# A change to a kernel

A Trainium2 kernel in raw Bass. Each change is traced through the code before it is run; then its result is given, and at the end why.

## The inputs

From the reference program:

~~~python
D_MODEL = 1024
BATCH = 1
SEQ = 256
DEPTH = 1
DEC_BATCH = 8
DEC_SEQ = 1
PAST_LEN = 2048
PAGE_SIZE = 128
POOL_WIDTH = D_MODEL // 2
POOL_GROUPS = 4
POOL_GROUP_DIM = POOL_WIDTH // POOL_GROUPS
POOL_WINDOWS = (2, 4, 8, 16)
POOL_HIST = max(POOL_WINDOWS) - 1
MLSTM_WIDTH = D_MODEL - POOL_WIDTH
MLSTM_HEADS = 4
HEAD_DIM = MLSTM_WIDTH // MLSTM_HEADS
CHUNK = 128
MIX_WIDTH = POOL_WIDTH + MLSTM_WIDTH
IN_COLS = POOL_WIDTH + 4 * MLSTM_WIDTH + 2 * MLSTM_HEADS
N_EXPERTS = 32
TOP_K = 4
D_FF = D_MODEL
SWIGLU_ALPHA = 1.702
SWIGLU_LIMIT = 7.0
MOE_BLOCK = 128
PLE_DIM = 256
DN_ALPHA = (2 * DEPTH) ** 0.25
DN_BETA = (8 * DEPTH) ** -0.25
LN_EPS = 1e-5
F32 = jnp.float32
kernel_name = 'hybrid_pool_mlstm_moe_deepnorm_step'
_drawn_inputs = setup_inputs
def setup_inputs(seed: int = 0) -> dict:
    key = jax.random.key(seed)
    ks = jax.random.split(key, 27)
    def nrm(k, shape, s):
        return s * jax.random.normal(k, shape, F32)
    H, dh = MLSTM_HEADS, HEAD_DIM
    return {
        'x_prompt': nrm(ks[0], (BATCH, SEQ, D_MODEL), 1.0),
        'x_sample': nrm(ks[1], (DEC_BATCH, DEC_SEQ, D_MODEL), 1.0),
        'state_pool': nrm(ks[2], (DEPTH, DEC_BATCH, POOL_HIST, POOL_WIDTH), 1.0),
        'state_mlstm_C': nrm(ks[3], (DEPTH, DEC_BATCH, H, dh, dh), 0.1),
        'state_mlstm_n': nrm(ks[4], (DEPTH, DEC_BATCH, H, dh), 0.1),
        'state_mlstm_m': nrm(ks[5], (DEPTH, DEC_BATCH, H), 0.5),
        'p_prompt': nrm(ks[6], (DEPTH, BATCH, SEQ, PLE_DIM), 1.0),
        'p_sample': nrm(ks[7], (DEPTH, DEC_BATCH, DEC_SEQ, PLE_DIM), 1.0),
        'w_in': nrm(ks[8], (DEPTH, D_MODEL, IN_COLS), D_MODEL ** -0.5),
        'b_i': nrm(ks[9], (DEPTH, H), 0.1),
        'b_f': jax.random.uniform(ks[10], (DEPTH, H), F32, 3.0, 6.0),
        'w_pool': nrm(ks[11], (DEPTH, POOL_GROUPS, POOL_GROUP_DIM, POOL_GROUP_DIM), POOL_GROUP_DIM ** -0.5),
        'pool_scale': 1.0 + nrm(ks[12], (DEPTH, POOL_WIDTH), 0.1),
        'mh_g': 1.0 + nrm(ks[13], (DEPTH, MLSTM_WIDTH), 0.1),
        'w_out': nrm(ks[14], (DEPTH, MIX_WIDTH, D_MODEL), DN_BETA * MIX_WIDTH ** -0.5),
        'ln1_g': 1.0 + nrm(ks[15], (DEPTH, D_MODEL), 0.1),
        'ln1_b': nrm(ks[16], (DEPTH, D_MODEL), 0.02),
        'w_router': nrm(ks[17], (DEPTH, D_MODEL, N_EXPERTS), D_MODEL ** -0.5),
        'b_router': nrm(ks[18], (DEPTH, N_EXPERTS), 0.01),
        'w_mlp1': nrm(ks[19], (DEPTH, N_EXPERTS, D_MODEL, 2 * D_FF), D_MODEL ** -0.5),
        'b_mlp1': nrm(ks[20], (DEPTH, N_EXPERTS, 2 * D_FF), 0.02),
        'w_mlp2': nrm(ks[21], (DEPTH, N_EXPERTS, D_FF, D_MODEL), DN_BETA * D_FF ** -0.5),
        'b_mlp2': nrm(ks[22], (DEPTH, N_EXPERTS, D_MODEL), 0.02),
        'ln2_g': 1.0 + nrm(ks[23], (DEPTH, D_MODEL), 0.1),
        'ln2_b': nrm(ks[24], (DEPTH, D_MODEL), 0.02),
        'w_ple': nrm(ks[25], (DEPTH, PLE_DIM, D_MODEL), DN_BETA * PLE_DIM ** -0.5),
        'w_ple_gate': nrm(ks[26], (DEPTH, D_MODEL, D_MODEL), D_MODEL ** -0.5),
    }
def setup_inputs(seed=0):
    import zlib
    import numpy as np
    out = dict(_drawn_inputs(seed))
    spreads = {}
    factors = {'b_router': 3.347, 'b_mlp1': 8.0, 'b_mlp2': 6.29, 'ln2_b': 2.974}
    for name, (base, spread) in spreads.items():
        noise = np.random.default_rng([zlib.crc32(name.encode()), seed]).standard_normal(out[name].shape)
        drawn = base * np.exp(spread * noise) if base else spread * noise
        out[name] = __import__('jax').numpy.asarray(drawn.astype(out[name].dtype))
    for name, factor in factors.items():
        out[name] = (out[name] * factor).astype(out[name].dtype)
    return out
~~~

## The kernel

This version passes the check below. Parts that the changes do not touch are left out, as marked.

~~~python
from contextlib import ExitStack
import numpy as np
import concourse.bass as bass
from concourse import mybir
F32 = mybir.dt.float32
BF16 = mybir.dt.bfloat16
I32 = mybir.dt.int32
U32 = mybir.dt.uint32
ALU = mybir.AluOpType
ACT = mybir.ActivationFunctionType
AX = mybir.AxisListType
P = 128
D = 1024
KD = D // P
SEQ = 256
SAMPLES = 8
# ... lines 17 to 24 left out
EXPERTS = 32
# ... lines 26 to 28 left out
BLOCK = 64
PASSES = -(-TOK // BLOCK)
STEP = 4
TABLE = PASSES * EXPERTS + 2 * STEP
# ... lines 33 to 36 left out
ALPHA = 2.0 ** 0.25
EPS = 1e-5
# ... lines 39 to 44 stand in the diff
LAST_PAIRS = (2, 3)
COLUMNS_IN = (0, 512, 1024, 1536, 2048)
# ... lines 47 to 49 left out
C_ID, C_CAUSAL, C_BEFORE, C_ONES, C_SLOT = 0, 128, 256, 384, 512
C_EXP = C_SLOT + BLOCK
# ... lines 52 to 60 left out
C_END = C_PLACE + TABLE
# ... lines 62 to 83 left out
def build(nc, consts, x_prompt, x_sample, state_pool, state_C, state_n, state_m, p_prompt, p_sample,
# ... lines 85 to 88 left out
    with ExitStack() as ctx:
# ... lines 90 to 92 left out
        def sem(name):
            if name not in sems:
                sems[name] = ctx.enter_context(nc.semaphore(name))
            return sems[name]
        ctx.enter_context(nc.allow_non_contiguous_dma(reason="gate columns and small states"))
        ring = sb("ring", [P, SLOTS, SLOT])
        cst = sb("cst", [P, C_END])
# ... lines 100 to 121 left out
        bank = [ctx.enter_context(nc.psum_tensor(f"bank{b}", [P, 512], F32)) for b in range(8)]
# ... lines 123 to 129 left out
        logits_bank = {0: bank[4], 2: bank[0], 1: bank[1]}
        TURNED = {0: ((bank[6], 0), (bank[7], 0)), 2: ((bank[1], 256),), 1: ((bank[6], 0), (bank[7], 0))}
        ident = cst[:, C_ID:C_ID + P]
        ones = cst[:, C_ONES:C_ONES + P]
# ... lines 134 to 166 left out
        row_terms = cst[:, C_BEFORE:C_BEFORE + 2 * EXPERTS]
        stack4 = cst[:, C_BEFORE + 2 * EXPERTS:C_BEFORE + 3 * EXPERTS]
        before16 = sb("before16", [P, P], BF16)[:, :]
        ones16 = sb("ones16", [P, P], BF16)[:, :]
        mask = sb("mask", [P, 3, EXPERTS], BF16)[:, :, :]
# ... lines 172 to 183 left out
        row_mv = [stat[:, 30 + 2 * c:32 + 2 * c] for c in range(3)]
        row_rstd = [stat[:, 38 + c:39 + c] for c in range(3)]
        ln2_cols = small[:, 126:142].rearrange("p (s k) -> p s k", s=2)
        ln1_cols = small[:, 142:158].rearrange("p (s k) -> p s k", s=2)
        ln1_shift = [stat[:, 58 + c:59 + c] for c in range(3)]
# ... lines 189 to 205 left out
        def part(n):
            off[0] += n
            return moe[:, off[0] - n:off[0]]
        late.append(part(SLOT))
        pos_table = part(3 * TABLE).rearrange("p (c n) -> p c n", c=3)
        gate_table = part(3 * GTABLE).rearrange("p (c n) -> p c n", c=3)
        onehot = part(3 * BLOCK).rearrange("p (c s) -> p c s", c=3)
# ... lines 213 to 216 left out
        padded = part(3 * (EXPERTS + PADS)).rearrange("p (c e) -> p c e", c=3)
        logits = padded[:, :, 0:EXPERTS]
        others = part(EXPERTS + PADS)
        row_term = part(3 * EXPERTS).rearrange("p (c e) -> p c e", c=3)
        weight = part(3 * EXPERTS).rearrange("p (c e) -> p c e", c=3)
        top = part(3 * 8).rearrange("p (c k) -> p c k", c=3)
        peak = part(3)
# ... lines 224 to 231 stand in the diff
        glu = part(256)
        lin = part(256)
        sig = part(256)
        act_out = part(512)
# ... lines 236 to 250 left out
        sample_sum = hist_mix[:, 512:768]
# ... lines 252 to 254 left out
        far_row = place_parts[0:1, 0:3 * EXPERTS]
        extra = sb("extra", [P, 1], I32)
        wrout = sb("wrout", [P, KD, EXPERTS])
        x1T = xT
        total = xT[:, :, :].rearrange("p k n -> p (k n)")[:, 0:2 * D].rearrange("p (c d) -> p c d", c=2)
# ... lines 260 to 287 left out
            return ring[:, 10 + c, 0:D]
        def final(c, n):
# ... lines 290 to 297 stand in the diff
        GATE_BANKS = {0: (bank[5][:, :], bank[0][:, :]), 2: (bank[1][:, 0:256],),
                      1: (bank[5][:, :], bank[0][:, 0:256], bank[2][:, 0:256])}
# ... lines 300 to 305 left out
        before = [2 if s < 4 else 1 if s < 10 else 0 for s in range(SLOTS)]
        @block.sync
        def _(sp):
# ... lines 309 to 325 left out
            sp.dma_start(cst[:, C_ID + P:C_END], consts[:, C_ID + P:C_END]).then_inc(sem("cst_in"), 16)
# ... lines 327 to 348 left out
            sp.dma_start(wrout[:, :, :], w_router[0].rearrange("(k p) e -> p k e", p=P)).then_inc(sem("wrout_in"), 16)
# ... lines 350 to 474 left out
        def _(pe):
# ... lines 476 to 572 left out
            pe.matmul(bank[7][:, 28:32], ones[0:HEADS, :], ddiag, start=True, stop=True).then_inc(sem("gcol_ps"), 1)
# ... lines 574 to 577 left out
            def sample_rows(i):
# ... lines 579 to 583 left out
                pe.transpose(bank[6][0:STATES, i * HD:(i + 1) * HD], scol[:, i, :], ident).then_inc(sem("srow_ps"), 1)
# ... lines 585 to 604 left out
            pe.matmul(bank[6][:, 0:STATES], ones[0:STATES, :], sdiag, start=True, stop=True).then_inc(sem("sbc_ps"), 1)
# ... lines 606 to 636 left out
            pe.wait_ge(sem("wsum_ready"), 2)
            pe.matmul(bank[7][:, 0:2 * EXPERTS], ones, row_terms, start=True, stop=False)
# ... lines 639 to 645 stand in the diff
            def turn_quarter(quarter):
                pe.wait_ge(sem("rows_summed"), 5 + quarter)
                if quarter:
                    pe.wait_ge(sem("x1T_done"), 4)
# ... lines 650 to 662 left out
            def turn_rows(c, half, ready):
                n = CHUNKS[c][1]
                pe.wait_ge(sem("rows_summed"), ready)
# ... lines 666 to 672 left out
            def router(c, done):
                t0, n = CHUNKS[c]
                pe.wait_ge(sem("x1T_done"), done)
                for k in range(KD):
                    q = k % 4
# ... lines 678 to 688 stand in the diff
                c = ORDER[i]
                n = CHUNKS[c][1]
                pe.wait_ge(sem("part_done"), i + 1)
                pe.matmul(logits_bank[c][0:n, P:P + EXPERTS], LOGIT_PARTS[c], stack4, start=True, stop=True)\
# ... lines 693 to 702 left out
            pe.transpose(bank[7][0:STATES, 0:P], scq, ident).then_inc(sem("scq_ps"), 1)
# ... lines 704 to 711 left out
            pe.transpose(bank[3][0:HEADS, 0:P], CT[:, :, HD], ident).then_inc(sem("cfin_ps"), 1)
# ... lines 713 to 721 left out
            last.then_inc(sem("pT_ps"), 1)
# ... lines 723 to 734 left out
            pe.wait_ge(sem("wsum_ready"), 2)
            router(0, 2)
            turn_rows(2, 0, 3)
            logit_rows(0)
            router(2, 3)
# ... lines 740 to 749 stand in the diff
                                     early_wple[:, k, 512 * half:512 * half + 512], start=(k == 0), stop=(k == 1))
                if ks[-1] == 1:
                    last.then_inc(sem("ple_ps"), 1)
            def early_samples():
                for k in range(2):
                    for q in range(4):
                        last = pe.matmul(EMBED_BANKS[2][0][32 * q:32 * q + SAMPLES, 0:256], early_pT[:, k, P:P + SAMPLES],
                                         early_wple[:, k, 256 * q:256 * q + 256], start=(k == 0), stop=(k == 1))
# ... lines 758 to 765 stand in the diff
                m = CHUNKS[c][1]
                for h in range(2):
                    at = 512 * h + 256 * part_
# ... lines 769 to 800 stand in the diff
                        if c < 2:
                            where, rows_ = onehot[0:m, c, 0:BLOCK], xtok[0:m, c, 512 * h:512 * h + 512]
                        else:
                            where, rows_ = onehot16, sample_parts[:, 512 * h:512 * h + 512]
                        last = pe.matmul(bank[2][BLOCK * h:BLOCK * (h + 1), :], where, rows_, start=(c == 0), stop=(c == 2))
                last.then_inc(sem("gathered"), 1)
            def turn_places():
# ... lines 808 to 811 left out
                last.then_inc(sem("pos_ps"), 1)
# ... lines 813 to 832 left out
            def landed(u, i4, closing, opening):
# ... lines 834 to 837 left out
                elif closing == 2 and u // UNITS in LAST_PAIRS:
                    if u % 4 == 2:
                        seen = STEP * UNITS // SLOTS + sum(slot_of(v) == s for v in range(UNITS * LAST_PAIRS[0], u + 1))
                        pe.wait_ge(sem(f"slot{s}"), 16 * (before[s] + seen))
# ... lines 842 to 846 left out
            def first_columns(rows_, t, q):
                return rows_.rearrange("p (x t i) -> p t x i", t=2, i=8)[:, t, BLOCK * q:BLOCK * (q + 1), :]
            def first_bank(t, q):
                return bank[q][BLOCK * t:BLOCK * (t + 1), :].rearrange("p (x i) -> p x i", i=8)
# ... lines 851 to 856 stand in the diff
                        pe.matmul(first_bank(t, q), sel[:, j % 2, 0:BLOCK],
                                  first_columns(bias_parts[:, 0:2 * FF], t, q), start=True, stop=False)
# ... lines 859 to 863 left out
                for k in range(KD):
# ... lines 865 to 871 left out
                    elif closing == 1 and j == 0 and k == len(late):
# ... lines 873 to 879 stand in the diff
                        product(k, rows_, 1).then_inc(sem("units_used"), 1)
                    elif k == KD - 2:
# ... lines 882 to 886 left out
                    if opening and j == 0 and k == 2:
                        pe.wait_ge(sem("places_split"), 1)
                        spread_places(0)
                    if opening and j in (1, 2) and k in (1, 3):
# ... lines 891 to 904 stand in the diff
                            early_samples()
                if opening and j > 0:
                    pe.wait_ge(sem("ple_done"), j)
                if not final_one:
                    if j == 0:
                        pe.wait_ge(sem("sample_moved"), 7)
                    pe.wait_ge(sem("onehot_ready"), n * 3 + 6)
# ... lines 912 to 930 left out
                for k in range(8):
# ... lines 932 to 937 left out
                    for h in range(2):
                        last = pe.matmul(bank[4][BLOCK * h:BLOCK * (h + 1), :], aT[:, m, BLOCK * t:BLOCK * (t + 1)],
# ... lines 940 to 943 left out
            pe.wait_ge(sem("onehot_ready"), 3)
# ... lines 945 to 950 stand in the diff
            pe.wait_ge(sem("ln1_in"), 48)
            pe.wait_ge(sem("passes_ready"), 1)
            npass = pe.value_load(extra[0:1, 0:1], min_val=0, max_val=PASSES - 1) + 1
            for j in range(STEP):
                expert(j, j, opening=True)
# ... lines 956 to 966 left out
            last.then_inc(sem("pT_ps"), 1)
            pe.wait_ge(sem("out_done"), npass * EXPERTS + 1)
            done = npass * (3 * EXPERTS)
            pe.wait_ge(sem("comb_read"), done + 1)
# ... lines 971 to 1011 left out
            pe.wait_ge(sem("comb_read"), done + 3)
# ... lines 1013 to 1017 left out
            pe.wait_ge(sem("comb_read"), done + 4)
# ... lines 1019 to 1030 left out
        def _(dve):
            counts = {}
            def step(ins, name="dve_chain"):
                counts[name] = counts.get(name, 0) + 1
                ins.then_inc(sem(name), 1)
                dve.wait_ge(sem(name), counts[name])
            TT = dve.tensor_tensor
            TS = dve.tensor_scalar
            STT = dve.scalar_tensor_tensor
# ... lines 1040 to 1054 left out
            def more(ins, name="dve_chain"):
                counts[name] = counts.get(name, 0) + 1
                ins.then_inc(sem(name), 1)
# ... lines 1058 to 1180 left out
            dve.wait_ge(sem("dve_chain"), counts["dve_chain"])
# ... lines 1182 to 1186 left out
            def head(c, num, dsum):
# ... lines 1188 to 1194 left out
                dve.wait_ge(sem("dve_chain"), counts["dve_chain"])
                for h in range(HEADS):
                    more(dve.bn_aggr(h_mv[:, h, :], h_bn[:, h, :]), "h_mv_ready")
                dve.wait_ge(sem("h_mv_ready"), counts["h_mv_ready"])
# ... lines 1199 to 1221 left out
            dve.wait_ge(sem("dve_chain"), counts["dve_chain"])
# ... lines 1223 to 1226 left out
            dve.wait_ge(sem("dve_chain"), counts["dve_chain"])
# ... lines 1228 to 1233 left out
            dve.wait_ge(sem("dve_chain"), counts["dve_chain"])
# ... lines 1235 to 1262 left out
            def moments(c, name):
                n = CHUNKS[c][1]
                width = 24 if c == 1 else 12
                dve.wait_ge(sem("dve_chain"), counts["dve_chain"])
                more(dve.bn_aggr(row_mv[c][0:n, :], row_bn[c][0:n, 0:width]), name)
            def ln1_scale(i, c):
                n = CHUNKS[c][1]
                dve.wait_ge(sem("row_rstd"), i + 1)
# ... lines 1271 to 1276 stand in the diff
                half_stats(c, half, x)
            def residual_quarter(quarter):
                x = xtok[:, 1, 512 + 256 * quarter:768 + 256 * quarter]
                step(STT(x, x, ALPHA, bank[5][:, 256 * quarter:256 * quarter + 256], ALU.mult, ALU.add), "rows_summed")
# ... lines 1281 to 1296 stand in the diff
            def peak_of(i):
                c = ORDER[i]
                n = CHUNKS[c][1]
                more(TS(peak[0:n, c:c + 1], top[0:n, c, PADS:PADS + 1], -1.0, None, ALU.mult), "top_ready")
            def gates_of(i):
                c = ORDER[i]
                n = CHUNKS[c][1]
                dve.wait_ge(sem("top_exp"), i + 1)
# ... lines 1305 to 1311 stand in the diff
                residual(0, half, bank[half])
            moments(0, "row_mv")
# ... lines 1314 to 1320 stand in the diff
            step(STT(x, x, ALPHA, mix2, ALU.mult, ALU.add), "rows_summed")
            for half in range(2):
                half_stats(2, half, x[:, 512 * half:512 * half + 512])
            moments(2, "row_mv")
            dve.wait_ge(sem("mix_ps"), 4)
            residual(1, 0, bank[2])
# ... lines 1327 to 1332 stand in the diff
            for quarter in range(2):
                more(dve.bn_stats(row_bn[1][:, 12 + 6 * quarter:18 + 6 * quarter],
                                  xtok[:, 1, 512 + 256 * quarter:768 + 256 * quarter]))
# ... lines 1336 to 1344 stand in the diff
                TT(onehot[:, 0:2], cst[:, C_SLOT:C_SLOT + BLOCK].unsqueeze(1).to_broadcast([P, 2, BLOCK]),
                   pos_table[:, 0:2, bass.ds(n, 1)].to_broadcast([P, 2, BLOCK]), ALU.is_equal)\
                  .then_inc(sem("onehot_ready"), 1)
                TT(onehot16, cst[0:3 * 32, C_SLOT:C_SLOT + BLOCK],
                   pos_table[0:3 * 32, 2, bass.ds(n, 1)].to_broadcast([3 * 32, BLOCK]), ALU.is_equal)\
                  .then_inc(sem("onehot_ready"), 1)
                dve.tensor_copy(sel[:, parity, :], cst[0:3 * EXPERTS, bass.ds(n + C_SEL, 1)]
                                .to_broadcast([3 * EXPERTS, P])).then_inc(sem("onehot_ready"), 1)
            def hot_turned(n, parity):
                dve.wait_ge(sem("hotT_ps"), n + 1)
                TS(hotT[:, parity, :], bank[5][:, 0:TOK], cst[:, bass.ds(n + C_PLACE, 1)], None, ALU.is_equal)\
                  .then_inc(sem("hotT_done"), 1)
            def turned(n):
                dve.wait_ge(sem("xgT_ps"), n + 1)
                for k in range(KD):
                    q, h = k % 4, k // 4
                    TS(xgT[:, q, h, :], bank[6][:, :].rearrange("p (q h s) -> p q h s", q=4, h=2)[:, q, h, :],
                       ln1_rows_of_fours[:, 0, 4 * h + q:4 * h + q + 1], ln1_rows_of_fours[:, 1, 4 * h + q:4 * h + q + 1],
                       ALU.mult, ALU.add).then_inc(sem("xgT_done"), 1)
# ... lines 1364 to 1375 left out
            def expert(n, j, final_one=False):
# ... lines 1377 to 1389 left out
                for q in range(2):
# ... lines 1391 to 1396 left out
                    TS(glu, hb[:, 0, :], LIMIT, None, ALU.min).then_inc(sem("halves_ready"), 1)
                    TS(lin, hb[:, 1, :], LIMIT, -LIMIT, ALU.min, ALU.max).then_inc(sem("halves_ready"), 1)
                    dve.wait_ge(sem("halves_ready"), n * 4 + 2 * q + 2)
                    STT(lin, lin, 1.0, glu, ALU.add, ALU.mult).then_inc(sem("h_read"), 1)
# ... lines 1401 to 1408 left out
            dve.wait_ge(sem("dve_chain"), counts["dve_chain"])
            dve.engine_nop().then_inc(sem("h_read"), 1)
            dve.engine_nop().then_inc(sem("comb_read"), 1)
            more(dve.tensor_copy(places, first.unsqueeze(2).to_broadcast([P, 3, 2, EXPERTS])))
            step(dve.tensor_reduce(gsum[:, 0:1], bank[3][:, 3 * EXPERTS:4 * EXPERTS], AX.X, ALU.max))
            step(TS(idx4, cst[:, C_LIM:C_LIM + 4], gsum[:, 0:1], None, ALU.is_lt))
            step(dve.tensor_reduce(gsum[:, 1:2], idx4, AX.X, ALU.add))
            dve.wait_ge(sem("dve_chain"), counts["dve_chain"])
            step(dve.tensor_copy(extra[:, :], gsum[:, 1:2]), "passes_ready")
# ... lines 1418 to 1447 stand in the diff
            with dve.Fori(0, npass * EXPERTS - STEP, STEP) as n:
# ... lines 1449 to 1452 left out
            done = npass * (3 * EXPERTS)
# ... lines 1454 to 1460 left out
            def normalise(i, c):
                n = CHUNKS[c][1]
                dve.wait_ge(sem("row_rstd"), i + 4)
# ... lines 1464 to 1484 left out
            dve.wait_ge(sem("comb_ps"), done + 1)
# ... lines 1486 to 1488 left out
            dve.wait_ge(sem("comb_ps"), done + 2)
            accumulate(2, npass * EXPERTS, LAST_BANKS[2])
            dve.wait_ge(sem("comb_ps"), done + 3)
# ... lines 1492 to 1508 left out
        def _(act):
            act.dma_start(ident, consts[:, C_ID:C_ID + P]).then_inc(sem("x_in0"), 16)
# ... lines 1511 to 1529 left out
            act.copy(gate_parts, bank[6][:, 0:TOK]).then_inc(sem("gates_done"), 1)
            act.wait_ge(sem("gates_ps"), 2)
            act.wait_ge(sem("gate_in"), 48)
            act.activation(gates[:, :], bank[6][0:2 * HEADS, 0:TOK], ACT.Identity, bias=gbias).then_inc(sem("gates_done"), 1)
# ... lines 1534 to 1538 left out
            act.activation(softp, softp, ACT.Ln, bias=one).then_inc(sem("soft_done"), 1)
# ... lines 1540 to 1546 left out
            act.activation(rows[:, ROW_SC, :], runmax[:, P:2 * P], ACT.Exp, bias=m1, scale=-1.0).then_inc(sem("rows_parts"), 1)
            empty_tile(5)
            def bias_part(part_):
                r = slice(0, (3 - part_) * EXPERTS)
                act.copy(bias_parts[r, :], bsrc[r, :]).then_inc(sem("bias_cast"), 1)
# ... lines 1552 to 1557 left out
            act.activation(s_col[S_T], s_col[S_T], ACT.Ln, bias=ones[0:STATES, 0:1]).then_inc(sem("soft_done"), 1)
            act.wait_ge(sem("bias_rest"), 1)
            bias_part(1)
            for c in range(2):
                act.wait_ge(sem("lag_ready"), 4 * (c + 1))
                act.activation(decayed[:, c], decayed[:, c], ACT.Exp, scale=-1.0).then_inc(sem("decay_act"), 1)
            empty_tile(9)
            act.wait_ge(sem("s_m_ready"), 1)
            for src, dst in ((s_gate[:, 0:1], S_DW), (s_col[S_INTER], S_SC)):
                act.activation(s_col[dst], src, ACT.Exp, bias=s_col[S_NM]).then_inc(sem("s_exp_done"), 1)
            act.activation(s_col[S_EMT], s_col[S_M], ACT.Exp, scale=-1.0).then_inc(sem("s_exp_done"), 1)
# ... lines 1569 to 1572 left out
            act.copy(ktok[:, 1], bank[5][:, :].rearrange("p (h d) -> p h d", h=HEADS)).then_inc(sem("ktok_done"), 1)
# ... lines 1574 to 1579 left out
            def root(out_, in_, name):
                act.activation(out_, in_, ACT.Sqrt, bias=eps[0:in_.shape[0], :]).then_inc(sem(name), 1)
# ... lines 1582 to 1588 left out
            act.copy(vtok[:, 1, :, 0:HD], bank[3][:, :].rearrange("p (h d) -> p h d", h=HEADS)).then_inc(sem("vtok_done"), 1)
            pool_group(3)
            empty_tile(17)
            empty_tile(18)
# ... lines 1593 to 1600 stand in the diff
            act.wait_ge(sem("h_mv_ready"), 8)
            act.wait_ge(sem("hn_ready"), 1)
# ... lines 1603 to 1606 left out
            act.copy(ncol_out[:, :], bank[3][0:HEADS, 0:P]).then_inc(sem("cfin_done"), 1)
            act.copy(Cfin, bank[4][:, :].rearrange("p (h d) -> p h d", h=HEADS)).then_inc(sem("cfin_done"), 1)
            def ln1_root(i, c):
                n = CHUNKS[c][1]
                act.wait_ge(sem("row_mv"), i + 1)
                root(row_rstd[c][0:n, :], row_mv[c][0:n, 1:2], "row_rstd")
            def ln1_rows(i, c, turned):
                n = CHUNKS[c][1]
                act.wait_ge(sem("ln1_scale"), i + 1 if c != 1 else i + 2)
# ... lines 1616 to 1622 left out
            def turned_rows(c, half, count):
                t0, n = CHUNKS[c]
                b, at = TURNED[c][half]
                ks, width = (4, P) if c < 2 else (KD, n)
                act.wait_ge(sem("x1T_ps"), count)
                act.copy(x1T[:, 4 * half:4 * half + ks, t0:t0 + n],
                         b[:, at:at + ks * width].rearrange("p (k t) -> p k t", k=ks)[:, :, 0:n])\
                   .then_inc(sem("x1T_done"), 1)
            def turned_quarter(quarter):
                act.wait_ge(sem("x1T_ps"), 5 + quarter)
                act.copy(x1T[:, 4 + 2 * quarter:6 + 2 * quarter, P:2 * P],
                         QUARTERS[quarter][:, 0:2 * P].rearrange("p (k t) -> p k t", k=2))\
                   .then_inc(sem("x1T_done"), 1)
            def parts_out(i):
                c = ORDER[i]
                act.wait_ge(sem("part_ps"), i + 1)
                act.copy(LOGIT_PARTS[c], logits_bank[c][:, 0:CHUNKS[c][1]]).then_inc(sem("part_done"), 1)
# ... lines 1640 to 1645 left out
            act.wait_ge(sem("pT_ps"), 1)
            act.wait_ge(sem("shT_done"), 1)
            act.copy(early_pT, bank[6][:, :].rearrange("p (k n) -> p k n", k=2)[:, :, 0:P + SAMPLES]).then_inc(sem("pT_done"), 1)
# ... lines 1649 to 1652 left out
                   .then_inc(sem("mix2_done"), 1)
# ... lines 1654 to 1659 left out
            parts_out(1)
            act.wait_ge(sem("sum_cleared"), 1)
            for half in range(2):
                act.dma_start(eout[BLOCK * half:BLOCK * half + 1, :], ln1_b[0:1, 512 * half:512 * half + 512])\
# ... lines 1664 to 1684 stand in the diff
                act.copy(embedded_rows[:, 512 * half:512 * half + 512], EMBED_BANKS[1][half][:, :]).then_inc(sem("ple_done"), 1)
            def expert(n, j, final_one=False):
                for q in range(2):
                    act.wait_ge(sem("halves_ready"), n * 4 + 2 * q + 1)
                    act.activation(sig, glu, ACT.Sigmoid, scale=SIG).then_inc(sem("sig_ready"), 1)
                if not final_one:
                    act.wait_ge(sem("gathered"), n + 3)
                    act.copy(hist_mix[:, 0:512], bank[2][:, :]).then_inc(sem("xg_copied"), 1)
                act.wait_ge(sem("aT_ps"), n + 1)
                act.copy(aT, bank[3][:, :].rearrange("p (m s) -> p m s", m=4)).then_inc(sem("aT_done"), 1)
                act.wait_ge(sem("units_used"), n * UNITS + UNITS)
                act.copy(eout, bank[4][:, :]).then_inc(sem("out_done"), 1)
            for part_ in range(2):
                act.wait_ge(sem("gathered"), part_ + 1)
                act.copy(hist_mix[:, 256 * part_:256 * part_ + 256], GATHER_PARTS[part_]).then_inc(sem("xg_copied"), 1)
# ... lines 1700 to 1709 left out
            act.copy(part_high, xtok[0:SAMPLES, 2, :]).then_inc(sem("part_cast"), 1)
# ... lines 1711 to 1714 left out
            act.copy(part_mid, xtok[0:SAMPLES, 2, :]).then_inc(sem("part_cast"), 1)
            act.wait_ge(sem("part_cast"), 2)
            act.copy(sample_parts[32:32 + SAMPLES, :], part_mid).then_inc(sem("sample_moved"), 1)
            act.wait_ge(sem("part_rest"), 2)
            act.copy(sample_parts[0:SAMPLES, :], part_high).then_inc(sem("sample_moved"), 1)
# ... lines 1720 to 1722 left out
            for j in range(STEP):
                if j in (1, 2):
                    embedded_early(j - 1)
                elif j == 3:
                    act.wait_ge(sem("ple_ps"), 3)
                    act.copy(embedded_samples, EMBED_BANKS[2][0][:, 0:256]).then_inc(sem("ple_done"), 1)
# ... lines 1729 to 1736 left out
            act.wait_ge(sem("pT_ps"), 2)
            act.copy(pT, P_BANK.rearrange("p (k t) -> p k t", k=2)).then_inc(sem("pT_done"), 1)
            act.activation(warm, eps, ACT.Sqrt)
            def last_root(i, c):
                n = CHUNKS[c][1]
                act.wait_ge(sem("row_mv"), i + 4)
# ... lines 1743 to 1751 left out
            def embedded():
                for half in range(2):
                    act.wait_ge(sem("ple_ps"), 4 + half)
                    act.copy(ring[:, 0, 512 * half:512 * half + 512], EMBED_BANKS[0][half][:, :]).then_inc(sem("ple_done"), 1)
# ... lines 1756 to 1784 left out
        def _(pool):
            chain = [0]
            def step(ins):
                chain[0] += 1
                ins.then_inc(sem("pool_chain"), 1)
                pool.wait_ge(sem("pool_chain"), chain[0])
# ... lines 1791 to 1852 left out
            pool.engine_nop().then_inc(sem("gates_table"), 1)
            pool.wait_ge(sem("mix_ps"), 3)
# ... lines 1855 to 1860 stand in the diff
                .then_inc(sem("ln1_scale"), 1)
            for i, c in enumerate(ORDER):
# ... lines 1863 to 1865 left out
                step(pool.tensor_scalar(table, weight[0:n, c, :].unsqueeze(1).to_broadcast([n, PASSES, EXPERTS]),
# ... lines 1867 to 1872 left out
            pool.tensor_tensor(rows_, rows_, part_high, ALU.subtract).then_inc(sem("part_rest"), 1)
            pool.wait_ge(sem("part_cast"), 2)
            pool.tensor_tensor(sample_parts[64:64 + SAMPLES, :], rows_, part_mid, ALU.subtract).then_inc(sem("part_rest"), 1)
            pool.wait_ge(sem("total_ready"), 2)
# ... lines 1877 to 1896 left out
~~~

## The check

Each version is built for the chip and then run in the instruction-level simulator with its race detector on. The run must end, and the outputs must be finite and agree with the reference within bounds. A version can fail by a data race, a semaphore race, a deadlock, NaN or inf, wrong values, a read of memory that it has not written, or a refusal by the build. The simulator fills memory that was never written with NaN and refuses most reads of bytes that still belong to an earlier tile.

## Change 1, to the kernel above

~~~diff
--- before.py
+++ after.py
@@ -39,6 +39,7 @@
 LIMIT = 7.0
 SIG = 1.702
 SLOTS = 16
+COMBINE_AT = ((1, 3, 5), (3, 5, 6))
 SLOT = 2048
 UNITS = 12
 FIRST = 4
@@ -224,8 +225,8 @@
         idx4 = part(4)
         gsum = part(4)
         gate_sum = part(6).rearrange("p (c k) -> p c k", c=3)
-        logit_parts = part(P + SAMPLES)
-        LOGIT_PARTS = {0: logit_parts[:, 0:P], 2: logit_parts[:, P:P + SAMPLES]}
+        logit_parts = part(P + SAMPLES + P)
+        LOGIT_PARTS = {0: logit_parts[:, 0:P], 2: logit_parts[:, P:P + SAMPLES], 1: logit_parts[:, P + SAMPLES:]}
         places = part(3 * 2 * EXPERTS).rearrange("p (c r e) -> p c r e", c=3, r=2)
         assert off[0] <= TILES * TOK
         off[0] = routing_at
@@ -290,8 +291,9 @@
             return total[0:n, c, :] if c < 2 else xtok[0:n, 2, :]
         LAST_BANKS = {0: (bank[7], bank[4]), 1: (bank[2], bank[3]), 2: (bank[5], bank[0])}
         QUARTERS = (bank[7], bank[6])
-        EARLY_PLACES = bank[4][:, 256:256 + 2 * EXPERTS]
-        FIRST_PLACES = {0: EARLY_PLACES[:, 0:EXPERTS], 2: EARLY_PLACES[:, EXPERTS:], 1: bank[3][:, EXPERTS:2 * EXPERTS]}
+        FIRST_PLACES = {0: bank[4][:, 256:256 + EXPERTS], 1: bank[3][:, EXPERTS:2 * EXPERTS],
+                        2: bank[4][:, 256 + EXPERTS:256 + 2 * EXPERTS]}
+        LAST_LOGITS = bank[0][:, 256:256 + P]
         GATHER_PARTS = (bank[2][:, 0:256], bank[7][:, 0:256])
         P_BANK = bank[1][:, 0:2 * P]
         EMBED_BANKS = {0: (bank[1], bank[6]), 1: (bank[3], bank[3]), 2: (bank[5],)}
@@ -639,7 +641,7 @@
             pe.matmul(bank[7][:, EXPERTS:2 * EXPERTS], ones[0:1, :], brout[:, :], start=False, stop=True)\
               .then_inc(sem("wsum_ps"), 1)
             project(19)
-            pe.wait_ge(sem("terms_done"), 2)
+            pe.wait_ge(sem("terms_done"), 1)
             for g in range(4):
                 last = pe.transpose(bank[7][0:HIST + SAMPLES, g * P:(g + 1) * P], ukeep[:, g, :], ident)
             last.then_inc(sem("cfin_ps"), 1)
@@ -678,11 +680,21 @@
                     last = pe.matmul(logits_bank[c][32 * q:32 * q + EXPERTS, 0:n], wrout[:, k, :], x1T[:, k, t0:t0 + n],
                                      start=(k < 4), stop=(k >= 4))
                 last.then_inc(sem("part_ps"), 1)
-            def router_last(ks, done):
+            def router_early():
+                pe.wait_ge(sem("x1T_done"), 4)
+                for k in range(4):
+                    last = pe.matmul(logits_bank[1][32 * k:32 * k + EXPERTS, 0:P], wrout[:, k, :], x1T[:, k, P:2 * P],
+                                     start=True, stop=True)
+                last.then_inc(sem("part_ps"), 1)
+            def router_late(ks, done):
+                if ks[0] == 4:
+                    pe.wait_ge(sem("part_done"), 3)
+                    pe.matmul(LAST_LOGITS.rearrange("p (r e) -> p r e", r=4), LOGIT_PARTS[1],
+                              stack4.unsqueeze(1).to_broadcast([P, 4, EXPERTS]), start=True, stop=False)
                 pe.wait_ge(sem("x1T_done"), done)
                 for k in ks:
-                    last = pe.matmul(logits_bank[1][:, P:P + EXPERTS], x1T[:, k, P:2 * P], wrout[:, k, :],
-                                     start=(k == 0), stop=(k == KD - 1))
+                    last = pe.matmul(LAST_LOGITS.rearrange("p (r e) -> p r e", r=4), x1T[:, k, P:2 * P],
+                                     wrout[:, k, :].unsqueeze(1).to_broadcast([P, 4, EXPERTS]), start=False, stop=(k == KD - 1))
                 if ks[-1] == KD - 1:
                     last.then_inc(sem("logits_ps"), 1)
             def logit_rows(i):
@@ -740,10 +752,13 @@
             mix(1, second, range(4, 6), (1,))
             turn_rows(1, 0, 4)
             logit_rows(1)
+            pe.wait_ge(sem("mask_ready"), 1)
+            pe.matmul(FIRST_PLACES[0], ones16[0:1, :], far_row[:, 0:EXPERTS], start=True, stop=False)
+            pe.matmul(FIRST_PLACES[0], before16, mask[:, 0, :], start=False, stop=True).then_inc(sem("pos_ps"), 1)
             mix(1, second, range(6, KD), (1,))
             def keep_dense(times):
                 for _ in range(times):
-                    pe.matmul(bank[2][:, 0:P], ident, ident, start=True, stop=True)
+                    pe.matmul(bank[1][:, 0:P], ident, ident, start=True, stop=True)
             def early_embedding(half, ks):
                 for k in ks:
                     last = pe.matmul(EMBED_BANKS[1][half][:, :], early_pT[:, k, 0:P],
@@ -758,8 +773,7 @@
                 last.then_inc(sem("ple_ps"), 1)
             def count_places(a):
                 m = CHUNKS[a][1]
-                pe.matmul(bank[3][:, EXPERTS:2 * EXPERTS], (before16 if a == 1 else ones16)[0:m, :], mask[0:m, a, :],
-                          start=False, stop=False)
+                pe.matmul(FIRST_PLACES[1], (before16 if a == 1 else ones16)[0:m, :], mask[0:m, a, :], start=False, stop=False)
                 return pe.matmul(bank[3][:, 3 * EXPERTS:4 * EXPERTS], ones16[0:m, :], mask[0:m, a, :],
                                  start=False, stop=(a == 1))
             def gather_part(c, part_):
@@ -769,32 +783,31 @@
                     last = pe.matmul(GATHER_PARTS[part_][BLOCK * h:BLOCK * (h + 1), :], onehot[0:m, c, 0:BLOCK],
                                      xtok[0:m, c, at:at + 256], start=(c == 0), stop=(c == 1))
                 return last
+            router_early()
             pe.wait_ge(sem("mask_ready"), 2)
             pe.wait_ge(sem("mix2_done"), 4)
-            pe.matmul(EARLY_PLACES, ones16[0:1, :], far_row[:, 0:2 * EXPERTS], start=True, stop=False)
-            pe.matmul(EARLY_PLACES[:, 0:EXPERTS], before16, mask[:, 0, :], start=False, stop=False)
-            pe.matmul(EARLY_PLACES[:, EXPERTS:2 * EXPERTS], ones16, mask[:, 0, :], start=False, stop=False)
-            pe.matmul(EARLY_PLACES[:, EXPERTS:2 * EXPERTS], before16[0:SAMPLES, :], mask[0:SAMPLES, 2, :],
-                      start=False, stop=True).then_inc(sem("pos_ps"), 1)
-            router_last((0, 1), 4)
+            pe.wait_ge(sem("onehot_ready"), 2)
+            pe.matmul(FIRST_PLACES[2], ones16[0:1, :], far_row[:, 0:EXPERTS], start=True, stop=False)
+            pe.matmul(FIRST_PLACES[2], ones16, mask[:, 0, :], start=False, stop=False)
+            pe.matmul(FIRST_PLACES[2], before16[0:SAMPLES, :], mask[0:SAMPLES, 2, :], start=False, stop=True)\
+              .then_inc(sem("pos_ps"), 1)
             turn_quarter(0)
-            router_last((2,), 4)
+            router_late((4, 5), 5)
             turn_quarter(1)
-            router_last((3,), 4)
-            router_last((4, 5), 5)
-            router_last((6, 7), 6)
-            pe.matmul(bank[3][:, EXPERTS:2 * EXPERTS], ones16[0:1, :], far_row[:, 0:EXPERTS], start=True, stop=False)
+            router_late((6, 7), 6)
+            pe.matmul(FIRST_PLACES[1], ones16[0:1, :], far_row[:, 0:EXPERTS], start=True, stop=False)
             count_places(0)
             count_places(2)
             pe.wait_ge(sem("ln1_ready"), 4)
-            pe.wait_ge(sem("early_hot"), 3)
+            pe.wait_ge(sem("onehot_ready"), 2)
             gather_part(0, 0)
             gather_part(0, 1)
+            pe.wait_ge(sem("early_hot"), 3)
+            gather_part(2, 0)
+            gather_part(2, 1)
             pe.wait_ge(sem("mask_ready"), 3)
             count_places(1).then_inc(sem("pos_ps"), 1)
-            pe.wait_ge(sem("early_hot"), 5)
-            gather_part(2, 0)
-            gather_part(2, 1)
+            keep_dense(1)
             def gather(n):
                 for c, (_, m) in enumerate(CHUNKS):
                     for h in range(2):
@@ -851,6 +864,7 @@
             def expert(n, j, closing=0, opening=False):
                 i4 = n - j
                 final_one = closing == 2 and j == STEP - 1
+                first_one = opening and j == 0
                 pe.wait_ge(sem("h_read"), n * 2 + 1)
                 for t in range(2):
                     for q in range(2):
@@ -873,7 +887,7 @@
                         pe.wait_ge(sem(f"slot{s}"), 16 * (before[s] + 1))
                     else:
                         landed(u, i4, closing, opening)
-                    if k == 5:
+                    if k == COMBINE_AT[first_one][2]:
                         pe.wait_ge(sem("comb_read"), n * 3 + 3)
                     if k < KD - 2:
                         product(k, rows_, 0)
@@ -891,14 +905,14 @@
                         if (j, k) == (1, 1):
                             pe.wait_ge(sem("ple_in"), 16)
                         early_embedding(j - 1, (k // 2,))
-                    if k == 1:
+                    if k == COMBINE_AT[first_one][0]:
                         pe.wait_ge(sem("out_done"), n + 1)
                         pe.wait_ge(sem("comb_read"), n * 3 + 1)
                         combine(0, (j + 1) % 2)
-                    elif k == 3:
+                    elif k == COMBINE_AT[first_one][1]:
                         pe.wait_ge(sem("comb_read"), n * 3 + 2)
                         combine(1, (j + 1) % 2)
-                    elif k == 5:
+                    elif k == COMBINE_AT[first_one][2]:
                         combine(2, (j + 1) % 2)
                         if opening and j == 3:
                             pe.wait_ge(sem("hotT_done"), 4)
@@ -945,6 +959,7 @@
             gather_part(1, 0).then_inc(sem("gathered"), 1)
             pe.wait_ge(sem("ln1_ready"), 6)
             gather_part(1, 1).then_inc(sem("gathered"), 1)
+            keep_dense(2)
             pe.wait_ge(sem("xg_copied"), 2)
             turn_gathered()
             turn_places()
@@ -1271,6 +1286,8 @@
                 step(dve.reciprocal(row_rstd[c][0:n, :], row_rstd[c][0:n, :]))
                 step(TS(ln1_shift[c][0:n, :], row_mv[c][0:n, 0:1], row_rstd[c][0:n, :], -1.0, ALU.mult, ALU.mult),
                      "ln1_scale")
+                more(STT(row_term[0:n, c, :], row_terms[0:n, 0:EXPERTS], ln1_shift[c][0:n, :],
+                         row_terms[0:n, EXPERTS:2 * EXPERTS], ALU.mult, ALU.add))
             def residual(c, half, b):
                 x = xtok[:, c, 512 * half:512 * half + 512]
                 step(STT(x, x, ALPHA, b[:, :], ALU.mult, ALU.add), "rows_summed")
@@ -1281,16 +1298,18 @@
             def route(i):
                 c = ORDER[i]
                 n = CHUNKS[c][1]
+                if c == 1:
+                    dve.wait_ge(sem("row_mv"), i + 1)
+                    step(TS(row_term[:, 1, :], row_terms[:, 0:EXPERTS], row_mv[1][:, 0:1], None, ALU.mult))
+                    dve.wait_ge(sem("row_rstd"), i + 1)
+                    step(dve.reciprocal(row_rstd[1], row_rstd[1]), "ln1_scale")
+                    step(STT(row_term[:, 1, :], row_term[:, 1, :], row_rstd[1], row_terms[:, EXPERTS:2 * EXPERTS],
+                             ALU.mult, ALU.subtract))
                 dve.wait_ge(sem("dve_chain"), counts["dve_chain"])
                 dve.wait_ge(sem("logits_ps"), i + 1)
-                dve.wait_ge(sem("row_mv"), i + 1)
-                step(STT(row_term[0:n, c, :], row_terms[0:n, 0:EXPERTS], row_mv[c][0:n, 0:1],
-                         logits_bank[c][0:n, P:P + EXPERTS], ALU.mult, ALU.add))
-                if c == 1:
-                    dve.wait_ge(sem("row_rstd"), i + 1)
-                    step(dve.reciprocal(row_rstd[c][0:n, :], row_rstd[c][0:n, :]), "ln1_scale")
-                step(STT(logits[0:n, c, :], row_term[0:n, c, :], row_rstd[c][0:n, :],
-                         row_terms[0:n, EXPERTS:2 * EXPERTS], ALU.mult, ALU.add))
+                raw = LAST_LOGITS[:, 0:EXPERTS] if c == 1 else logits_bank[c][0:n, P:P + EXPERTS]
+                step(STT(logits[0:n, c, :], raw, row_rstd[c][0:n, :], row_term[0:n, c, :],
+                         ALU.mult, ALU.subtract if c == 1 else ALU.add))
                 step(dve.max(top[0:n, c, :], padded[0:n, c, :]))
                 step(dve.match_replace(others[0:n, :], top[0:n, c, :], padded[0:n, c, :], -PAD))
                 step(TS(mask[0:n, c, :], others[0:n, 0:EXPERTS], -PAD, None, ALU.is_equal), "mask_ready")
@@ -1305,7 +1324,7 @@
                 step(dve.tensor_tensor_reduce(weight[0:n, c, :], weight[0:n, c, :], mask[0:n, c, :], 1.0, 0.0, ALU.mult,
                                               ALU.add, gate_sum[0:n, c, 0:1]))
                 step(dve.reciprocal(gate_sum[0:n, c, 1:2], gate_sum[0:n, c, 0:1]), "gate4_ready")
-            dve.wait_ge(sem("terms_done"), 2)
+            dve.wait_ge(sem("terms_done"), 1)
             dve.wait_ge(sem("x_again"), 48)
             for half in range(2):
                 dve.wait_ge(sem("mix_ps"), half + 1)
@@ -1314,7 +1333,7 @@
             step(dve.memset(pos_table, FAR))
             more(dve.memset(padded[:, :, EXPERTS:], PAD))
             dve.tensor_copy(sel[:, 0, :], cst[0:3 * EXPERTS, C_SEL:C_SEL + 1].to_broadcast([3 * EXPERTS, P]))\
-               .then_inc(sem("onehot_ready"), 2)
+               .then_inc(sem("onehot_ready"), 1)
             ln1_scale(0, 0)
             dve.wait_ge(sem("mix2_done"), 4)
             x = xtok[0:SAMPLES, 2, :]
@@ -1327,6 +1346,11 @@
             route(0)
             ln1_scale(1, 2)
             route(1)
+            def first_hot(c):
+                TT(onehot[:, c], cst[:, C_SLOT:C_SLOT + BLOCK], FIRST_PLACES[c][:, 0:1].to_broadcast([P, BLOCK]), ALU.is_equal)\
+                  .then_inc(sem("onehot_ready"), 1)
+            dve.wait_ge(sem("pos_ps"), 1)
+            first_hot(0)
             dve.wait_ge(sem("mix_ps"), 5)
             for quarter in range(2):
                 residual_quarter(quarter)
@@ -1336,9 +1360,8 @@
             moments(1, "row_mv")
             first = pos_table[:, :, 0:EXPERTS]
             route(2)
-            dve.wait_ge(sem("pos_ps"), 2)
-            TT(onehot[:, 1], cst[:, C_SLOT:C_SLOT + BLOCK], FIRST_PLACES[1][:, 0:1].to_broadcast([P, BLOCK]), ALU.is_equal)\
-              .then_inc(sem("onehot_ready"), 1)
+            dve.wait_ge(sem("pos_ps"), 3)
+            first_hot(1)
             step(dve.tensor_copy(first[:, 1], FIRST_PLACES[1]))
             dve.wait_ge(sem("early_hot"), 1)
             def one_hot(n, parity):
@@ -1418,30 +1441,33 @@
             def begin_sum(dst, c, name):
                 n = CHUNKS[c][1]
                 step(STT(dst, xtok[0:n, c, :], ALPHA, ln1_row[0:n, :], ALU.mult, ALU.mult), name)
+            for i in range(3):
+                peak_of(i)
             dve.wait_ge(sem("small_out"), 16 * SMALL_OUTS)
             turned(0)
-            dve.wait_ge(sem("pos_ps"), 3)
+            dve.wait_ge(sem("pos_ps"), 4)
             step(dve.tensor_copy(place_parts, bank[3][0:2 * EXPERTS, 0:TOK]))
             lower = slice(EXPERTS, 2 * EXPERTS)
             step(TT(place_parts[lower, :], bank[3][lower, 0:TOK], place_parts[lower, :], ALU.subtract), "places_split")
             for i in range(3):
-                peak_of(i)
-            more(dve.memset(sample_sum, 0.0))
-            for c in range(3):
+                gates_of(i)
+            def further_places(c):
                 more(TT(pos_table[:, c, EXPERTS:PASSES * EXPERTS].rearrange("p (b e) -> p b e", b=PASSES - 1),
                         first[:, c, :].unsqueeze(1).to_broadcast([P, PASSES - 1, EXPERTS]),
                         cst[:, C_BLK + 1:C_BLK + PASSES].unsqueeze(2).to_broadcast([P, PASSES - 1, EXPERTS]), ALU.add))
-            hot_turned(0, 0)
+            further_places(2)
+            dve.wait_ge(sem("dve_chain"), counts["dve_chain"])
             dve.wait_ge(sem("ln1_in"), 16)
-            begin_sum(total[:, 0, :], 0, "total_ready")
-            dve.wait_ge(sem("dve_chain"), counts["dve_chain"])
+            dve.wait_ge(sem("sum_cleared"), 1)
             for q in range(4):
                 groups = [a.rearrange("b (h q j) -> b q h j", h=2, q=4)[:, q] for a in (xtok[0:SAMPLES, 2, :], ln1_row[0:SAMPLES, :])]
                 more(STT(sample_sum[32 * q:32 * q + SAMPLES, :].rearrange("b (h j) -> b h j", h=2), groups[0], ALPHA,
                          groups[1], ALU.mult, ALU.mult), "sample_begun")
-            for i in range(3):
-                gates_of(i)
-            begin_sum(total[:, 1, :], 1, "total_ready")
+            for c in range(2):
+                begin_sum(total[:, c, :], c, "total_ready")
+                further_places(c)
+            hot_turned(0, 0)
+            dve.wait_ge(sem("dve_chain"), counts["dve_chain"])
             dve.wait_ge(sem("passes_ready"), 1)
             npass = dve.value_load(extra[0:1, 0:1], min_val=0, max_val=PASSES - 1) + 1
             dve.wait_ge(sem("gates_table"), 1)
@@ -1593,8 +1619,7 @@
             act.wait_ge(sem("h_mv_ready"), 4)
             root(h_rstd, h_mv[:, :, 1], "h_rstd")
             act.wait_ge(sem("wsum_ps"), 1)
-            act.activation(row_terms[:, 0:EXPERTS], bank[7][:, 0:EXPERTS], ACT.Copy, scale=-1.0).then_inc(sem("terms_done"), 1)
-            act.copy(row_terms[:, EXPERTS:], bank[7][:, EXPERTS:2 * EXPERTS]).then_inc(sem("terms_done"), 1)
+            act.copy(row_terms, bank[7][:, 0:2 * EXPERTS]).then_inc(sem("terms_done"), 1)
             empty_tile(19)
             act.wait_ge(sem("cfin_ps"), 1)
             act.copy(urow[:, :], bank[7][0:HIST + SAMPLES, :]).then_inc(sem("cfin_done"), 1)
@@ -1664,21 +1689,19 @@
                    .then_inc(sem("ln1_in"), 16)
             ln1_rows(1, 2, 3)
             turned_rows(1, 0, 4)
-            def early_hot(c, seen):
-                hot = onehot[:, c]
-                act.wait_ge(sem("early_hot"), seen)
-                act.activation(hot, cst[:, C_SLOT:C_SLOT + BLOCK], ACT.Abs, bias=pos_table[:, c, 0:1], scale=-1.0)\
-                   .then_inc(sem("early_hot"), 1)
-                act.wait_ge(sem("early_hot"), seen + 1)
-                act.activation(hot, hot, ACT.Relu, bias=ones[:, 0:1], scale=-1.0).then_inc(sem("early_hot"), 1)
-            act.wait_ge(sem("pos_ps"), 1)
-            act.copy(pos_table[:, 0:3:2, 0:EXPERTS], EARLY_PLACES.rearrange("p (c e) -> p c e", c=2))\
+            parts_out(2)
+            act.wait_ge(sem("pos_ps"), 2)
+            act.copy(pos_table[:, 0:3:2, 0:EXPERTS], bank[4][:, 256:256 + 2 * EXPERTS].rearrange("p (c e) -> p c e", c=2))\
                .then_inc(sem("early_hot"), 1)
-            early_hot(0, 1)
             turned_quarter(0)
             turned_quarter(1)
             ln1_root(2, 1)
-            early_hot(2, 3)
+            hot = onehot[:, 2]
+            act.wait_ge(sem("early_hot"), 1)
+            act.activation(hot, cst[:, C_SLOT:C_SLOT + BLOCK], ACT.Abs, bias=pos_table[:, 2, 0:1], scale=-1.0)\
+               .then_inc(sem("early_hot"), 1)
+            act.wait_ge(sem("early_hot"), 2)
+            act.activation(hot, hot, ACT.Relu, bias=ones[:, 0:1], scale=-1.0).then_inc(sem("early_hot"), 1)
             ln1_rows(2, 1, 6)
             def embedded_early(half):
                 act.wait_ge(sem("ple_ps"), half + 1)
@@ -1855,6 +1878,10 @@
             step(pool.memset(combine_in, 0.0))
             for half in range(2):
                 step(pool.memset(hotT[BLOCK * half:BLOCK * half + 1, 1, :], 1.0))
+            pool.wait_ge(sem("pT_ps"), 1)
+            pool.wait_ge(sem("wsum_ready"), 2)
+            pool.wait_ge(sem("rows_summed"), 3)
+            step(pool.memset(sample_sum, 0.0))
             pool.engine_nop().then_inc(sem("sum_cleared"), 1)
             pool.wait_ge(sem("ln1_scale"), 3)
             pool.tensor_scalar(ln1_shift[1], row_mv[1][:, 0:1], row_rstd[1], -1.0, ALU.mult, ALU.mult)\
~~~

### Trace

1. Hunks in order.
 - `COMBINE_AT` is indexed by a bool.
 - `logit_parts` grows by 128 columns, and `places` shifts.
 - `FIRST_PLACES[0]` and `[2]` stay in bank 4; `LAST_LOGITS` is bank 0, columns 256:384.
 - `terms_done` drops from 2 to 1.
 - `router_early` (bank 1) and `router_late` (bank 0) replace `router_last`.
 - The chunk 0 places matmul moves ahead; `pos_ps` gains one increment; `keep_dense` writes bank 1.
 - Gathers are reordered with new waits on `onehot_ready` and `early_hot`.
 - Combine positions of the first expert become k = 3, 5, 6.
 - DVE: `row_term` is precomputed, `first_hot` is added, and the setup before the loop is reordered.
 - Act: one `row_terms` copy, `parts_out(2)`, and a shorter `early_hot` sequence.
 - Pool: memset of `sample_sum` before `sum_cleared`.

2. Router algebra. `row_terms[:, 0:32]` now holds +wsum, called A; the second half, B, is unchanged. For chunks 0 and 2, `ln1_shift` = -mean*rstd and `row_term` = A*shift + B, so logits = raw*rstd + row_term = (raw - mean*A)*rstd + B. For chunk 1, `row_term` = A*mean, then *rstd - B, and the final `ALU.subtract` gives raw*rstd - A*mean*rstd + B. Both match the old formula, where A was negated.

3. Ordering of `row_term`. `ln1_scale` issues it with `more` after a waited step on `ln1_shift`. `route` opens its read with `dve.wait_ge(sem("dve_chain"), counts["dve_chain"])`. In `route(2)` each producer is a `step`, and `row_mv` 3 and `row_rstd` 3 are waited. `row_terms` is covered by DVE's `terms_done` 1; Act now increments once, and both printed waiters ask for 1.

4. Chunk 1 partial sums. `router_early` writes bank 1, partitions 32k..32k+31, columns 0:128, for k=0..3, each a complete group in its own quadrant. All 128 partitions are written, so Act's [128,128] copy reads no unwritten element. Earlier use of bank 1: the turned chunk 2 rows at column 256 are read before `x1T_done` 3, and the wait here is 4. `part_ps` becomes 3, and `parts_out(2)` makes `part_done` 3.

5. Does the accumulation in bank 0 keep its bits? The `stack4` matmul has start=True on 128 columns in the shape [4,32]; k=4..7 follow with start=False, and the last increments `logits_ps` to 3. Between them PE writes only banks 7 and 6 (`QUARTERS`). DVE read chunk 2's logits from bank 0 before `mask_ready` 2, which PE has awaited; Act's read ended by `part_done` 2, before `logits_ps` 2. `stack4` sums the four quadrants, so k=0..3 enter once in each of the four repeats. A source with step 0 is only a read. The vector STT has one PSUM tensor input, which is legal.

6. Places. At `mask_ready` 1 PE writes columns 256:288 of bank 4; `route(0)`'s read of that bank is over. Is `mix2_done` 4, formerly explicit, lost? DVE waits for it before the chunk 2 residual, hence before `route(0)`, so `mask_ready` 1 carries it. `far_row`'s writer is left out. The second group has start=True in the same bank, which clears bits and not data, so chunk 0's places survive; it waits for `onehot_ready` 2.

7. `onehot_ready`: the `sel` copy gives 1, `first_hot(0)` 2, `first_hot(1)` 3. The later waits of 3 and n*3+6 see the same total of 3 as before. `first_hot(0)` waits `pos_ps` 1, issued before the remaining mix. Bank 4 is read by DVE before onehot 2, then written by PE, then read by Act at `pos_ps` 2: no overlap.

8. `pos_ps`: 1 chunk 0, 2 chunk 2, 3 `count_places(1)`, 4 `turn_places`. Printed waits are DVE 1, 3, 4 and Act 2. `early_hot` ends at 3: copy, Abs, Relu. PE's wait of 3 covers the chunk 2 gather; chunk 0's is covered by onehot 2. Gather groups run 0, 2, 1 with start at 0 and stop at 1, with no second start in banks 2 or 7.

9. Cycle among PE, Act and DVE? PE: `router_early` needs `x1T_done` 4; then mask 2, onehot 2, `turn_quarter(0)` with `rows_summed` 5, `part_done` 3, `x1T_done` 5. Act: `turned_rows(1,0,4)`, `parts_out(2)`, `pos_ps` 2, quarters. DVE: `first_hot(0)`, then residual quarters after `mix_ps` 5, whose matmuls precede `router_early`. Each wait points backwards, so the order can be run.

10. `keep_dense` overwrites bank 1 columns 0:128. Act's last read of it is covered by `part_done` 3, and DVE no longer reads chunk 1 logits there. `P_BANK` and `first_bank` are written later on PE, whose matmuls complete in program order.

11. Pool's memset of `sample_sum` waits `pT_ps` 1, `wsum_ready` 2 and `rows_summed` 3. The old DVE memset also followed `small_out`; whether an output DMA reads columns 512:768 of `hist_mix` is left out. Act waits `sum_cleared` only after `mix2_done` and `parts_out(1)`, while `rows_summed` 3 needs only earlier Act work, so no cycle arises. DVE now waits `sum_cleared` before writing rows 32q..32q+7, which orders the two writers.

12. DVE setup. `peak_of` precedes `gates_of`, and Act's exponent stands in unprinted lines. `turned(0)` needs `xg_copied` 2, which Act gives before them. `begin_sum` for chunks 0 and 1 follows `pos_ps` 4, after the PE's x1T reads and `ln1_ready` 6, so the alias `total = xT` is free. Counts `total_ready` 2 and `sample_begun` 4 are unchanged. `further_places` for all chunks is covered by the final chain wait.

13. First expert combine. At n=0, combine(0) at k=3 needs `comb_read` 1 (the nop), combine(1) at k=5 needs 2, combine(2) at k=6 needs 3. The wait uses the same index. `spread_places(0)` at k=2 now precedes combine(0), and DVE's `hot_turned` reads bank 5 later than before. Would combine(0) write bank 5 during that read? Its banks are in left-out lines. `hot_turned(0,0)` itself needs only that spread, so no cycle arises.

14. Space: `logit_parts` grows by 128 columns inside the asserted `TILES * TOK`; the sum cannot be formed. `LOGIT_PARTS[1]` is written after `part_ps` 3, behind all the mix matmuls on PE.

15. Weighing: no printed line shows a fault. The riskiest new access is the chunk 2 start=True write in bank 4 beside DVE's read of chunk 0, closed by `pe.wait_ge(sem("onehot_ready"), 2)`. Residual doubt sits in the early `sample_sum` memset and combine(0)'s bank. The forecast is a pass.

Verdict before the run: it passes the check (chance of passing: 79 in 100).

### Result

The version passed the check. It also gave the right result on a Trainium2 chip.

## Why change 1 passed

A near version failed with a data race:

~~~text
PsumBankConflict: PSUM bank conflict (core 0): PE WRITE(bank4) and the earlier DVE READ(bank4) both use PSUM bank 4, partitions 0-31, and nothing orders them: the earlier instruction is DVE instruction #187 and engine PE is only synchronized with DVE instructions through #186.
Prior Instruction I-3980 : DVE TensorTensor wait:S[pos_ps]>=1 out=[dt.float32@proj_set+3059:[[5280, 128], [1, 64]]] in=[dt.float32@cst_set+512:[[1084, 128], [1, 64]], dt.float32@bank4_set+256:[[512, 128], [0, 64]]] op=AluOpType.is_equal  update:S[onehot_ready]++1
[cut]
~~~

From that version to this one:

~~~diff
--- before.py
+++ after.py
@@ -787,4 +787,5 @@
             pe.wait_ge(sem("mask_ready"), 2)
             pe.wait_ge(sem("mix2_done"), 4)
+            pe.wait_ge(sem("onehot_ready"), 2)
             pe.matmul(FIRST_PLACES[2], ones16[0:1, :], far_row[:, 0:EXPERTS], start=True, stop=False)
             pe.matmul(FIRST_PLACES[2], ones16, mask[:, 0, :], start=False, stop=False)
~~~

The tightest spot is bank 4. DVE's `first_hot(0)` reads `FIRST_PLACES[0]`, column 256 of that bank, once `pos_ps` reaches 1. PE then opens chunk 2's group in `FIRST_PLACES[2]`, columns 288 to 319 of the same bank. The columns are disjoint, but the Trainium skill's PSUM page says two engines collide on one bank and 32-partition quadrant whatever the columns.

`pe.wait_ge(sem("onehot_ready"), 2)` keeps them apart. The `sel` copy now adds 1 instead of 2, and `first_hot(0)` makes 2, so the wait ends only after the read.

The near version lacked only that line. Its message names this read, `TensorTensor wait:S[pos_ps]>=1` on bank 4 at offset 256, as DVE instruction #187, with PE synchronized through #186. Number 186 is likely the mask write of `route(1)`, which raises `mask_ready` to 2 just before `first_hot(0)`. The later `onehot_ready` wait before `gather_part(0, 0)` stands behind the write and cannot help. In the kernel before the change DVE made no such read: Act copied both places after `pos_ps` 1, raised by the last matmul of the single group that then held both.

The trace in hindsight. The forecast was right. Steps 6 and 7 decided it: the second bank 4 group waits for `onehot_ready` 2, which counts the `sel` copy and `first_hot(0)`; step 15 named that line. One detail of step 5 is false: "Between them PE writes only banks 7 and 6". `turn_quarter(0)` comes before the `stack4` matmul, so only `turn_quarter(1)` falls inside the group, and by `QUARTERS` its bank is 6; bank 0 is untouched either way. Steps 6, 11, 13 and 14 left points on unprinted lines: `far_row`'s writer, output DMAs reading `sample_sum`, the bank of `combine(0)`, and the space total. The clean run, with the race detector on, settles that none of these failed in the check.

To carry over. When one PSUM group is split so that a second engine reads its first part before PE starts the next part in the same bank and quadrant, check that PE waits on a semaphore raised by that read itself or by a later compute instruction of the same engine, or is otherwise ordered after the read, and not only after the instruction before it, even where the columns are disjoint.
